# A change to a kernel

A Trainium2 kernel in raw Bass. Each change is traced through the code before it is run; then its result is given, and at the end why.

## The inputs

From the reference program:

~~~python
D_MODEL = 1024
BATCH = 1
SEQ = 256
DEPTH = 2
CHUNK = 64
N_MIXERS = 4
N_A = len(range(0, DEPTH, N_MIXERS))
N_B = len(range(1, DEPTH, N_MIXERS))
N_C = len(range(2, DEPTH, N_MIXERS))
N_D = len(range(3, DEPTH, N_MIXERS))
EPS = 1e-6
Q_BLOCK = 128
MLA_HEADS = 16
MLA_NOPE = 64
MLA_ROPE = 32
MLA_QK = MLA_NOPE + MLA_ROPE
MLA_V = 64
MLA_Q_RANK = 384
MLA_KV_RANK = 256
ROPE_BASE = 10000.0
ML_HEADS = 4
ML_QK = D_MODEL // 8
ML_V = D_MODEL // 4
GATE_CAP = 15.0
GLA_HEADS = 4
GLA_K = D_MODEL // 8
GLA_V = D_MODEL // 4
GLA_GATE_RANK = 16
GLA_TAU = 16.0
CONV_WIDTH = 31
D_FF = 4 * D_MODEL
N_A_LAYERS = DEPTH // 2
N_B_LAYERS = DEPTH - N_A_LAYERS
D_FF_2 = 2816
CONV_WIDTH_2 = 3
N_HEADS = 16
N_KV_GROUPS = 4
HEADS_PER_GROUP = N_HEADS // N_KV_GROUPS
HEAD_DIM = D_MODEL // N_HEADS
N_BRANCH = 3
CMP_BLOCK = 32
CMP_STRIDE = 16
CMP_HIDDEN = 2 * HEAD_DIM
SLC_BLOCK = 64
N_SELECT = 16
WINDOW = 512
N_BUCKETS = 32
MAX_EXACT = N_BUCKETS // 2
MAX_DISTANCE = 4096
NEG = -1e30
def setup_inputs(seed=0):
    out = dict(first_inputs(seed))
    for name, value in second_inputs(seed + 1).items():
        if name != "x":
            out[name + "_2"] = value
    return out
def setup_inputs(seed=0):
    import zlib
    import numpy as np
    out = dict(_drawn_inputs(seed))
    spreads = {}
    factors = {'norm_mix': 2.83,
     'mla_q_norm': 8.0,
     'mla_kv_norm': 8.0,
     'mla_q_gain': 8.0,
     'mla_k_gain': 8.0,
     'mlstm_head_norm': 6.938,
     'ffn1_norm_2': 8.0,
     'mix_norm_2': 3.63,
     'ffn2_norm_2': 21.486,
     'attn_q_norm_2': 27.336,
     'kv_norm_2': 26.603,
     'k_norm_2': 23.448,
     'cmp_pe_k_2': 106.845,
     'cmp_pe_v_2': 199.555,
     'rel_bias_2': 29.062}
    for name, (base, spread) in spreads.items():
        noise = np.random.default_rng([zlib.crc32(name.encode()), seed]).standard_normal(out[name].shape)
        drawn = base * np.exp(spread * noise) if base else spread * noise
        out[name] = __import__('jax').numpy.asarray(drawn.astype(out[name].dtype))
    for name, factor in factors.items():
        out[name] = (out[name] * factor).astype(out[name].dtype)
    return out
~~~

## The kernel

This version passes the check below. Parts that the changes do not touch are left out, as marked.

~~~python
from contextlib import ExitStack
import numpy as np
import concourse.bass as bass
from concourse import mybir
F32 = mybir.dt.float32
F32R = mybir.dt.float32r
ACT = mybir.ActivationFunctionType
ALU = mybir.AluOpType
AX_X = mybir.AxisListType.X
P = 128
S = 256
TB = S // P
D = 1024
KD = D // P
BLK = 8
TILE = BLK * P
RING = 4
# ... lines 18 to 21 left out
H, NOPE, ROPE, VD = 16, 64, 32, 64
QK = NOPE + ROPE
# ... lines 24 to 31 left out
G, HG, DH = 4, 4, 64
NC, CSTRIDE, CBLOCK = 15, 16, 32
NC0 = 7
BUCKETS = 32
STAGES = [
    ("dq", 3, 3), ("dkv", 2, 2), ("kr", 1, 1), ("uk", 2, 4), ("uq", 5, 6), ("uv", 2, 4), ("wo_a", 8, 8),
    ("up_0", 32, 32), ("down_0", 32, 8),
    ("mgate", 2, 2), ("mqk", 8, 8), ("mv", 8, 4), ("mo", 8, 4), ("wo_m", 8, 8),
# ... lines 40 to 46 stand in the diff
for _name, _tiles, _outs in STAGES:
    TILE0[_name], OUT0[_name] = N_TILES, N_OUTS
# ... lines 49 to 59 left out
COPIES = 16
CONST = {}
N_CONST = 0
for _name, _n in [("ident", P), ("blockdiag", P), ("causal", P), ("select", MH * P), ("onehot", 2 * S), ("cos", TB * ROPE),
                  ("sin", TB * ROPE), ("valid", TB), ("groups", G)]:
    CONST[_name] = N_CONST
# ... lines 66 to 91 left out
    at = CONST["onehot"]
# ... lines 93 to 96 left out
def build(nc, x_in, tiles, vecs, rows, consts, rel_bias, w1c_k, w1c_v, w2c_k, w2c_v, y_out):
    ctx = ExitStack()
    with ctx:
        def sb(name, shape, dt=F32):
            return ctx.enter_context(nc.sbuf_tensor(name, shape, dt))
        def sem(name):
            return ctx.enter_context(nc.semaphore(name))
        raw = [sb(f"raw{s}", [P, TILE]) for s in range(RING)]
# ... lines 105 to 113 stand in the diff
        con = sb("con", [P, N_CONST])
        ones = sb("ones", [P, P])
        eps = sb("eps", [P, 1])
        std = sb("std", [P, 64])
        rstd = sb("rstd", [P, 64])
        ssq = sb("ssq", [P, S])
        stdb = sb("stdb", [P, S])
        rb = sb("rb", [P, S])
# ... lines 122 to 129 left out
        with nc.sbuf_tensor("os", [P, KD * 2 * S], F32R) as os_:
            pass
        bias = sb("bias", [P, H * S])
        with nc.sbuf_tensor("w1c_all", [P, 2 * 16 * P], F32) as w1c_all:
            pass
        xs = sb("xs", [P, KD * 2 * S], F32R)
        sb("apart_h", [P, 128])
        with nc.sbuf_tensor("hs", [P, FF1 * 2 * S], F32R) as hs:
# ... lines 138 to 142 left out
        def bank(b, a=0, z=BANK, p=slice(None)):
            return psum[p, b * BANK + a:b * BANK + z]
        def const(name, a, z, p=slice(None)):
            at = CONST[name]
            return con[p, at + a:at + z]
        ident = const("ident", 0, P)
        STAT, RB = 4, 5
        tile_loaded = [sem(f"tile_loaded{s}") for s in range(RING)]
        hi_ready, lo_ready = sem("hi_ready"), sem("lo_ready")
        tile_done = sem("tile_done")
        out_read = sem("out_read")
        half_ready = sem("half_ready")
        vec_loaded, loaded = sem("vec_loaded"), sem("loaded")
        x_loaded = [sem(f"x_loaded{j}") for j in range(4)]
        n_gates = sem("n_gates")
        const_ready = sem("const_ready")
        ssq_ready = sem("ssq_ready")
        stat_done, std_ready = sem("stat_done"), sem("std_ready")
        sq_ready = sem("sq_ready")
        xhi_ready, xs_ready = sem("xhi_ready"), sem("xs_ready")
        hhi_ready, hs_ready = sem("hhi_ready"), sem("hs_ready")
        sil_ready = sem("sil_ready")
        x_ready = sem("x_ready")
        dve_step = sem("dve_step")
        stored = sem("stored")
# ... lines 168 to 174 stand in the diff
        a_pT, a_pTs, a_pv, a_o = (sem(f"a_{n}") for n in ("pT", "pTs", "pv", "o"))
        o_turn = {n: sem(f"turn_{n}") for n in ("o_a", "o_m", "o_n")}
        m_gates, m_tanh, m_rows, m_at, m_cols, m_floor, m_bcd, m_st, m_logw, m_exp, m_ptd = (
            sem(f"m_{n}") for n in ("gates", "tanh", "rows", "at", "cols", "floor", "bcd", "st", "logw", "exp", "ptd"))
        m_one_, m_num, m_hd, m_sqd, m_stdd, m_gated = (sem(f"m_{n}") for n in ("one", "num", "hd", "sqd", "stdd", "gated"))
        c_loaded, c_sqd, c_sum, c_std, c_bias, c_gelu, c_kc, c_kcsqd, c_kcss, c_kcstdd = (
            sem(f"c_{n}") for n in ("loaded", "sqd", "sum", "std", "bias", "gelu", "kc", "kcsqd", "kcss", "kcstdd"))
        c_flat_, c_swap, c_swapped = (sem(f"c_{n}") for n in ("flat", "swap", "swapped"))
        c_kn, c_kt, c_kT, c_hd, c_vcd, c_end = (sem(f"c_{n}") for n in ("kn", "kt", "kT", "hd", "vcd", "end"))
        n_gturn, n_sqd, n_sum, n_std_, n_root, n_scaled, n_turn, n_qTd, n_clog, n_cexp, n_cTs, n_co = (
            sem(f"n_{n}") for n in ("gturn", "sqd", "sum", "std", "root", "scaled", "turn", "qTd", "clog", "cexp", "cTs", "co"))
        n_s, n_log, n_exp, n_pT, n_pTd, n_pv, n_od, n_added, n_oo = (
            sem(f"n_{n}") for n in ("s", "log", "exp", "pT", "pTd", "pv", "od", "added", "oo"))
        half0, hid0, sil0, n_half, n_hid, n_sil = {}, {}, {}, 0, 0, 0
        SCALED = ["down_0", "down_1", "out_0", "out_1", "out_2", "out_3"]
        for name, _, outs in STAGES:
            half0[name], hid0[name], sil0[name] = n_half, n_hid, n_sil
            kind = name.split("_")[0]
            if kind == "up":
                n_half += outs
# ... lines 195 to 201 stand in the diff
                self.base, self.n = 0, 0
# ... lines 203 to 224 left out
        qkT = [part(14272 + 512 * j, 512) for j in range(2)]
# ... lines 226 to 237 left out
        ASQ = part(2048, KD * S)
# ... lines 239 to 268 left out
        w1c = [w1c_all[:, 16 * P * j:16 * P * (j + 1)] for j in range(2)]
        c_at = FF2 * 2 * S
# ... lines 271 to 277 stand in the diff
        c_r = part(c_at + 4880, 16)
        c_pe = part(c_at + 4896, 2)
        c_hid, c_kcsq, c_kcstd, c_kcr = ([part(c_at + 3840 + 64 * j, G * NC) for j in range(2)],
                                         *(part(c_at + 3840 + 64 * j, G * NC) for j in (2, 3, 4)))
# ... lines 282 to 286 left out
        n_ss = part(6304, TB * H)
# ... lines 288 to 294 stand in the diff
        n_mn, n_ri, n_sc = ([part(13504 + 16 * j + 4 * w, 4) for w in range(4)] for j in range(3))
        n_cl = [part(13568 + H * NC * tb, H * NC) for tb in range(TB)]
# ... lines 297 to 299 left out
        NEXT = dict(zip(RES, NORMS[2:]))
# ... lines 301 to 321 left out
        def out_bank(name, k):
# ... lines 323 to 328 left out
        block = ctx.enter_context(nc.Block())
# ... lines 330 to 355 left out
        def _(pool):
# ... lines 357 to 361 left out
            def take_lo(s, t):
                pool.wait_ge(hi_ready, t + 1)
                pool.tensor_tensor(w_lo[s][:, :], raw[s][:, :], w_hi[s][:, :].bitcast(F32), ALU.subtract).then_inc(lo_ready, 1)
            def stage(h, first):
                def cols(t, size):
                    return t.rearrange("p (t c) -> p t c", t=TB)[:, :, h * size:(h + 2) * size].rearrange("p t (h d) -> p t h d", h=2)
                def then(ins):
                    then.n += 1
                    ins.then_inc(pool_step, 1)
                    pool.wait_ge(pool_step, then.n)
# ... lines 372 to 374 left out
                gains = gq.unsqueeze(1).unsqueeze(1).to_broadcast([P, TB, 2, QK])
                pool.tensor_tensor(ks[:, :, :, 0:NOPE], cols(k_tok, NOPE), rk.to_broadcast([P, TB, 2, NOPE]), ALU.mult)
# ... lines 377 to 382 stand in the diff
            pool.wait_ge(a_keys, 1)
            for h in (0, 2):
                stage(h, h)
            pool.wait_ge(out_read, OUT0["uq"] + 6)
# ... lines 387 to 391 left out
            pool.wait_ge(lo_ready, POOL_TILES[1][0])
            for t in range(*POOL_TILES[1]):
                take_lo(t % RING, t)
            pool.wait_ge(lo_ready, POOL_TILES[2][0])
# ... lines 396 to 416 left out
        def _(act):
            def split(t, q=0):
                if isinstance(q, int) and t + RING * q >= N_TILES:
                    return
                s = t % RING
                act.wait_ge(tile_loaded[s], (q + (t // RING + 1)) * 16)
                if t >= RING:
                    act.wait_ge(tile_done, q * RING + (t + 1 - RING))
                act.activation(w_hi[s][:, :], raw[s][:, :], ACT.Copy).then_inc(hi_ready, 1)
# ... lines 426 to 435 left out
            def used(name, tiles_, first=0):
                for t in range(TILE0[name] + first, TILE0[name] + tiles_):
                    split(t + RING)
# ... lines 439 to 512 left out
            def mla():
# ... lines 514 to 527 left out
                def squares(n):
                    src = HEAD_SQ[n][0]
                    if n >= 3:
                        act.wait_ge(head_sum, n - 2)
                    act.activation(mscr[n % 3][:, 0:src.shape[-1]], src, ACT.Square).then_inc(head_sq, 1)
# ... lines 533 to 580 left out
            def mlstm():
# ... lines 582 to 598 left out
                def squares(h):
                    act.wait_ge(m_hd, h + 1)
                    for tb in range(TB):
                        n = len(squares.done)
                        if n:
                            act.wait_ge(m_sqd, n)
                        act.activation(m_sq, m_h[:, tb * D + h * MV:tb * D + (h + 1) * MV], ACT.Square,
                                       accum_out=m_ss[:, tb * MH + h:tb * MH + h + 1]).then_inc(m_sqd, 1)
                        squares.done.append((h, tb))
                squares.done = []
                def gates(g):
                    for tb in range(TB):
                        o = OUT0["mo"] + 2 * g + tb
                        act.wait_ge(tile_done, TILE0["mo"] + 4 * g + 4)
                        act.wait_ge(out_read, o)
                        act.activation(m_o[:, tb * D + g * 512:tb * D + (g + 1) * 512], bank(o % 4), ACT.Sigmoid,
                                       scale=rstd[:, tb:tb + 1]).then_inc(out_read, 1)
# ... lines 616 to 618 left out
                between = {("mv", 1): [floors, lambda: exps(0)], ("mv", 2): [lambda: exps(1)], ("mv", 3): [lambda: exps(2)],
                           ("mv", 4): [lambda: exps(3)], ("mo", 1): [lambda: squares(0)],
                           ("mo", 2): [lambda: squares(1), lambda: squares(2)], ("mo", 3): [lambda: squares(3), roots],
                           ("mo", 4): [lambda: gates(0)], ("mo", 5): [lambda: out_hi("o_m", range(3), VEC["head_norm"])],
                           ("mo", 6): [lambda: out_hi("o_m", [3], VEC["head_norm"])]}
# ... lines 624 to 631 left out
            def nsa_kv():
# ... lines 633 to 639 left out
                for o in range(4):
                    used("kvc", o + 1, o)
                    if o >= 2:
# ... lines 643 to 651 stand in the diff
            def compression_outputs():
                act.dma_start(w2c[0], w2c_k).then_inc(c_loaded, 16)
# ... lines 654 to 664 left out
            def compressed_hidden():
                act.wait_ge(c_bias, 1)
                for j in range(2):
                    act.activation(c_hid[j], bank(4, j * P, j * P + G * NC), ACT.Gelu_apprx_tanh, bias=c_pe[:, j:j + 1]).then_inc(c_gelu, 1)
            def compressed_squares():
                act.wait_ge(c_kc, 1)
                act.activation(c_kcsq, bank(6, 0, G * NC), ACT.Square).then_inc(c_kcsqd, 1)
            def compressed_roots():
                act.wait_ge(c_kcss, 1)
                act.activation(c_kcstd, bank(5, 64, 64 + G * NC), ACT.Sqrt, bias=eps[:, 0:1], scale=1.0 / DH).then_inc(c_kcstdd, 1)
# ... lines 675 to 682 stand in the diff
                    act.wait_ge(n_root, 1)
                    for tb in range(TB):
                        ins = act.activation(n_gate[:, tb * 3 * H:(tb + 1) * 3 * H], bank(7, tb * 3 * H, (tb + 1) * 3 * H), ACT.Exp,
                                             scale=n_nr[:, tb:tb + 1])
                    ins.then_inc(n_gates, 1)
                def squares(g):
                    if g:
                        act.wait_ge(n_sum, 2)
                    for tb in range(TB):
                        act.wait_ge(out_read, OUT0["nq"] + 2 * g + tb + 1)
                        act.activation(n_sq[:, tb * 512:(tb + 1) * 512], nq_tok[:, tb * D + g * 512:tb * D + (g + 1) * 512],
                                       ACT.Square).then_inc(n_sqd, 1)
# ... lines 695 to 698 left out
                def queries_turned(g):
                    act.wait_ge(n_turn, g + 1)
                    for b in range(2):
                        act.activation(n_qTa[:, (2 * g + b) * 512:(2 * g + b + 1) * 512], bank(4 + b), ACT.Copy).then_inc(n_qTd, 1)
# ... lines 703 to 719 left out
                def probs_turned(k, e):
# ... lines 721 to 723 left out
                    for br in range(2):
                        act.wait_ge(n_pT, 2 * h + br + 1)
# ... lines 726 to 741 stand in the diff
                    probs_turned(k, 0)
# ... lines 743 to 746 left out
                        compressed_exps(1)
# ... lines 748 to 754 stand in the diff
            act.wait_ge(const_ready, 3)
            for k in range(KD):
                act.wait_ge(x_loaded[k // 2], 16)
                split_x(hi_part(xs, k), x[:, k * S:(k + 1) * S], vec[:, VEC["mix_0"] + k:VEC["mix_0"] + k + 1])
# ... lines 759 to 761 left out
            for k in range(KD):
                if k == 4:
                    split(2)
                act.activation(ASQ[:, k * S:(k + 1) * S], x[:, k * S:(k + 1) * S], ACT.Square).then_inc(sq_ready, 1)
            mla()
            act.wait_ge(bias_done, 1)
            act.dma_start(bias_dram, bias_row[:, :].unsqueeze(1).broadcast_to((H, COPIES, 2 * S))).then_inc(bias_out, 16)
# ... lines 769 to 801 left out
        def _(dve):
            steps = Steps()
            def then(ins):
                dve.wait_ge(dve_step, steps.mark(ins))
            def hi_of(ap):
                return ap.bitcast(F32)
            def take_lo(t, q=0):
                if isinstance(q, int) and t + RING * q >= N_TILES:
                    return
                s = t % RING
                if isinstance(q, int) and t + RING * q in (first for first, _ in DVE_TILES if first):
                    dve.wait_ge(lo_ready, t + RING * q)
                dve.wait_ge(hi_ready, q * RING + (t + 1))
                dve.tensor_tensor(w_lo[s][:, :], raw[s][:, :], hi_of(w_hi[s][:, :]), ALU.subtract).then_inc(lo_ready, 1)
            def clear_sums(name):
                dve.memset(ssq[:, :], 0.0).then_inc(ssq_ready, 1)
# ... lines 818 to 837 left out
            def plain(name, outs, dst, p=slice(None), lo=False, between=None):
                for o in range(outs):
                    dve.wait_ge(tile_done, TILE0[name] + o + 1)
                    dve.tensor_tensor(dst(o), bank((OUT0[name] + o) % 4, 0, S, p), rb[p, :], ALU.mult).then_inc(out_read, 1)
                    if lo:
# ... lines 843 to 852 stand in the diff
                    for t in range(tiles_(o - 1) if o else 0, tiles_(o) - 1):
                        take_lo(TILE0[name] + t + RING)
                        each(t)
                    dve.wait_ge(tile_done, TILE0[name] + tiles_(o))
                    src = bank((OUT0[name] + o) % 4)
                    if len(d.shape) == 3:
                        src = src.rearrange("p (n d) -> p n d", d=DH)
                    dve.tensor_scalar(d, src, rstd[:, col + o % 2:col + o % 2 + 1], None, ALU.mult).then_inc(out_read, 1)
                    if o + 1 == outs or tiles_(o + 1) > tiles_(o):
                        take_lo(TILE0[name] + tiles_(o) - 1 + RING)
                        each(tiles_(o) - 1)
            def residual_one(name):
                t0, o0, norm_ = TILE0[name], OUT0[name], NEXT[name]
                if name != "cout":
                    dve.wait_ge(lo_ready, t0 + RING)
                for o in range(KD):
                    xo = x[:, o * S:(o + 1) * S]
                    dve.wait_ge(tile_done, t0 + o + 1)
                    dve.tensor_tensor(xo, bank((o0 + o) % 4, 0, S), xo, ALU.add).then_inc(out_read, 1)
# ... lines 872 to 878 left out
            def residual(name, per):
                t0, o0 = TILE0[name], OUT0[name]
                x0 = KD * SCALED.index(name)
                def four(i):
                    for u in range(4):
# ... lines 884 to 892 left out
                        if name in NEXT:
                            chunk = i * (8 * S) + u * 2 * S
                            norm_ = NEXT[name]
# ... lines 896 to 981 left out
            def mla():
# ... lines 983 to 990 left out
                dve.wait_ge(sq_ready, SQ0["cq"] + 1)
                first, second = (ASQ[:, 0:2 * KQ * S].rearrange("p (k s) -> p k s", s=KQ * S)[:, :, n * S:(n + 1) * S] for n in range(2))
                then(dve.tensor_tensor(first, first, second, ALU.add))
                dve.tensor_tensor(ASQ[:, 0:S], ASQ[:, 0:S], ASQ[:, 2 * S:3 * S], ALU.add).then_inc(cq_added, 1)
                for t in range(TILE0["uq"], TILE0["uq"] + 2):
                    take_lo(t)
                dve.wait_ge(loaded, 16 * 3)
# ... lines 998 to 1006 stand in the diff
                    src, d, first = HEAD_SQ[n]
                    w = src.shape[-1]
                    dve.wait_ge(head_sq, n + 1)
                    dve.tensor_reduce(ss[:, first:first + w // d], mscr[n % 3][:, 0:w].rearrange("p (n d) -> p n d", d=d), AX_X, ALU.add)\
                       .then_inc(head_sum, 1)
                def up_kv(name, dst, g):
                    for tb in range(TB):
                        last = {"uk": 1 + g, "uv": 1 + g, "uq": (2, 3, 5)[g]}[name]
                        dve.wait_ge(tile_done, TILE0[name] + last)
# ... lines 1016 to 1023 left out
                dve.wait_ge(a_rope, 1)
# ... lines 1025 to 1129 left out
                        dve.wait_ge(tile_done, TILE0["mv"] + 4 * g + 4)
                        dve.tensor_scalar(v4[:, tb, 2 * g:2 * g + 2, 0:MV], bank((OUT0["mv"] + 2 * g + tb) % 4).rearrange("p (h c) -> p h c", h=2),
                                          rstd[:, tb:tb + 1], None, ALU.mult).then_inc(out_read, 1)
# ... lines 1133 to 1173 left out
            def nsa_kv():
# ... lines 1175 to 1185 left out
                for tb in range(TB):
                    dve.wait_ge(c_sqd, tb + 1)
# ... lines 1188 to 1204 stand in the diff
                kn3 = kn_tok.rearrange("p (n d) -> p n d", d=DH)
                then(dve.tensor_tensor(kn3, kn3, c_r.unsqueeze(2).to_broadcast([P, 16, DH]), ALU.mult))
                gains = row[:, ROW["ks"]:ROW["ks"] + 2 * DH].rearrange("p (b d) -> p b d", b=2)
                then(dve.tensor_tensor(gains, gains, row[:, ROW["nq"]:ROW["nq"] + DH].unsqueeze(1).to_broadcast([P, 2, DH]), ALU.mult))
# ... lines 1209 to 1222 left out
            def compressed():
# ... lines 1224 to 1229 left out
                for e in range(2):
                    rows = slice(e * DH, (e + 1) * DH)
# ... lines 1232 to 1240 left out
            def nsa():
# ... lines 1242 to 1245 left out
                def gates():
                    dve.wait_ge(n_gates, 1)
                    then(dve.tensor_scalar(n_gate, n_gate, 1.0, None, ALU.add))
                    then(dve.reciprocal(n_gate, n_gate))
                def evacuate(g):
                    for tb in range(TB):
                        dve.wait_ge(tile_done, TILE0["nq"] + 4 * g + 4)
                        dve.tensor_scalar(nq_tok[:, tb * D + g * 512:tb * D + (g + 1) * 512], bank((OUT0["nq"] + 2 * g + tb) % 4),
                                          n_nr8[:, tb:tb + 1], None, ALU.mult).then_inc(out_read, 1)
# ... lines 1255 to 1301 left out
                def logits(k, e):
                    h = 2 * k + e
                    dve.wait_ge(n_s, h + 1)
                    if k >= 2:
                        dve.wait_ge(n_exp, h - 3)
                    for tb, (a, z) in enumerate([(0, P), (P, 3 * P)]):
                        table = bias[:, h * S + (P if tb == 0 else 0):(h + 1) * S]
                        for br in range(2):
                            m = 2 * tb + br
                            ins = dve.tensor_tensor_reduce(out=n_l[h % 4][:, br * 384 + a:br * 384 + z], in0=bank(n_bank[2 * e + br], a, z), in1=table,
                                                           scale=1.0, scalar=3.0e38, op0=ALU.add, op1=ALU.min,
                                                           accum_out=n_mn[h % 4][:, m:m + 1])
                    ins.then_inc(n_log, 1)
                def outputs(k, e):
# ... lines 1316 to 1322 left out
                    if h >= 4:
# ... lines 1324 to 1330 stand in the diff
                dve.memset(n_cpT, 0.0)
# ... lines 1332 to 1345 stand in the diff
                        logits(k + 1, 0)
                        dve.wait_ge(n_s, 2 * k + 4)
# ... lines 1348 to 1356 left out
                    if k + 1 < PAIRS:
# ... lines 1358 to 1363 stand in the diff
                outputs(PAIRS - 1, 0)
# ... lines 1365 to 1367 left out
            for k in range(KD):
                g = VEC["mix_0"] + k
                rest_x(lo_part(xs, k), x[:, k * S:(k + 1) * S], vec[:, g:g + 1], hi_part(xs, k), k + 1)
# ... lines 1371 to 1383 stand in the diff
            residual_one("wo_a")
# ... lines 1385 to 1413 left out
        def _(pe):
            def odd_matmul(b=7):
                pe.matmul(bank(b, 448, 508), const("blockdiag", 0, P), ones[:, 0:60], start=True, stop=True)
            def narrow_product(out_bank, lhs, k, src, first, last, inside=None):
                s, c = lhs
                x_hi, x_lo = src[:, k * 2 * S:k * 2 * S + S], src[:, k * 2 * S + S:(k + 1) * 2 * S]
                out = bank(out_bank, 0, S)
                pe.matmul(out, w_hi[s][:, c:c + P], x_hi, start=first, stop=False)
                pe.matmul(out, w_hi[s][:, c:c + P], x_lo, start=False, stop=False)
                if inside:
                    inside()
                return pe.matmul(out, w_lo[s][:, c:c + P], x_hi, start=False, stop=last)
# ... lines 1426 to 1442 left out
            def feature(name, outs, xs_name, src=xs, norm_=None, between=None, norm_at=0, inside=None):
# ... lines 1444 to 1517 left out
            def token_major(name, groups, chunks, k0=0, xs_name=None, src=xs, norm_=None, between=None):
                t0, o0 = TILE0[name], OUT0[name]
                for n in range(groups * chunks):
                    g, c = divmod(n, chunks)
                    s, col = (t0 + n // 2) % RING, n % 2 * 512
                    pe.wait_ge(lo_ready, t0 + n // 2 + 1)
                    if c == 0:
                        pe.wait_ge(out_read, o0 + 2 * g + 1 - 3)
                    if xs_name and g == 0:
                        pe.wait_ge(xs_ready, XS0[xs_name] + 1 + ((k0 + c + KKV) % (KQ + KKV) if xs_name == "cq" else k0 + c))
                    for tb in range(TB):
                        x_hi, x_lo = (src[:, (k0 + c) * 2 * S + part_ * S + tb * P:][:, 0:P] for part_ in range(2))
                        out = bank((o0 + 2 * g + tb) % 4)
                        pe.matmul(out, x_hi, w_hi[s][:, col:col + 512], start=c == 0, stop=False)
                        pe.matmul(out, x_hi, w_lo[s][:, col:col + 512], start=False, stop=False)
                        ins = pe.matmul(out, x_lo, w_hi[s][:, col:col + 512], start=False, stop=c == chunks - 1)
                    if n % 2 == 1 or n == groups * chunks - 1:
                        ins.then_inc(tile_done, 1)
                    if norm_ and n == chunks // 2:
                        sums(norm_)
                    if between and n in between:
                        between[n]()
            def turn_narrow(name, width):
                pe.wait_ge(out_read, OUT0[name] + 1)
                f = fsum[OUT0[name] % 4][0:width, :]
                for tb in range(TB):
                    ins = pe.transpose(bank(7, tb * width, (tb + 1) * width), f[:, tb * P:(tb + 1) * P], const("ident", 0, width, slice(0, width)))
                return ins
            def turn_outputs(name, src, ready, chunks=range(KD)):
                pe.wait_ge(*ready)
                for k in chunks:
# ... lines 1549 to 1553 left out
                        pe.wait_ge(xs_ready, XS0[name] + k - 2)
                    for tb in range(TB):
# ... lines 1556 to 1562 stand in the diff
                pe.matmul(bank(6, 0, 2 * S, slice(0, H)), relb[:, :], const("onehot", 0, 2 * S, slice(0, BUCKETS + 1)), start=True, stop=True)\
                  .then_inc(row_ready, 1)
                token_major("uk", 2, KKV, KQ, "cq", os_, "cq", {0: lambda: turn_narrow("kr", ROPE).then_inc(a_rope, 1)})
                token_major("uq", 3, KQ, 0, "cq", os_)
                token_major("uv", 2, KKV, KQ, None, os_)
                def turn(i, u):
# ... lines 1569 to 1572 left out
                    for n, src in enumerate((q_st, k_st)):
                        src = src[u // 2].rearrange("p (t h d) -> p t h d", t=TB, h=2)
                        for tb in range(TB):
                            at_ = (n * TB + tb) * P
# ... lines 1577 to 1600 left out
                    pe.matmul(bank(b, P, P + VD + 1), pT[:, 2 * P:3 * P], v[1], start=False, stop=True).then_inc(a_pv, 1)
                pe.wait_ge(out_read, OUT0["uv"] + 2)
# ... lines 1603 to 1609 stand in the diff
                warm(8, 6)
                turn_probs(0, 0)
# ... lines 1612 to 1666 left out
            def swap_rows(o):
                pe.wait_ge(c_flat_, o + 1)
                if o >= 2:
                    pe.wait_ge(c_swapped, o - 1)
                pe.matmul(bank(6 + o % 2, 0, S), c_turned_rows, c_flat[o], start=True, stop=True).then_inc(c_swap, 1)
            def keys_turned():
                pe.wait_ge(c_kn, 1)
                pe.wait_ge(c_swapped, 4)
# ... lines 1675 to 1679 left out
            def compress():
                pe.wait_ge(c_loaded, 16 * 10)
                pe.wait_ge(out_read, OUT0["kvc"] + 4)
# ... lines 1683 to 1689 stand in the diff
                pe.wait_ge(c_gelu, 1)
                pe.wait_ge(c_kT, 2)
                pe.matmul(bank(6, 0, G * NC), w2c[0], c_hid[0], start=True, stop=True).then_inc(c_kc, 1)
                pe.wait_ge(c_gelu, 2)
                pe.matmul(bank(7, 0, DH, slice(0, G * NC)), c_hid[1], w2c[1][:, 0:DH], start=True, stop=True).then_inc(c_vcd, 1)
            def compressed_sums():
                pe.wait_ge(c_kcsqd, 1)
                pe.matmul(bank(5, 64, 64 + G * NC), const("blockdiag", 0, P), c_kcsq, start=True, stop=True).then_inc(c_kcss, 1)
            def nsa():
                def turn_queries(g):
                    pe.wait_ge(n_scaled, 2 * g + 2)
                    if g:
                        pe.wait_ge(n_pTd, 8)
                    for j in range(4):
                        for tb in range(TB):
                            col = j % 2 * S + tb * P
                            ins = pe.transpose(bank(4 + j // 2, col, col + P), nq_tok[:, tb * D + (4 * g + j) * P:][:, 0:P], ident)
                    ins.then_inc(n_turn, 1)
                def compressed_scores(g):
                    for j in range(4):
                        for tb in range(TB):
                            at_ = (4 * g + j) * S + tb * P
# ... lines 1712 to 1724 left out
                def score(k, e, br, q0, q1, k1, at_):
                    rows = slice(e * DH, (e + 1) * DH)
                    key0 = (br * 2 + k % 2) * S
                    return pe.matmul(bank(n_bank[2 * e + br], at_, at_ + k1), n_qTa[rows, k * S + q0:k * S + q1],
                                     kT[rows, key0:key0 + k1], start=True, stop=True)
                BLOCKS = [(br, *block) for br in range(2) for block in ((0, P, P, 0), (P, S, S, P))]
# ... lines 1731 to 1758 left out
                def values(k, e):
# ... lines 1760 to 1765 left out
                    for tb, blocks in enumerate((((0, 0),), ((1, 0), (2, 1)))):
                        for br in range(2):
                            at_ = (2 * tb + br) * P
                            for n, (block, sb_) in enumerate(blocks):
                                first_v = ((sb_ * 2 + br) * G + w) * (DH + 1)
# ... lines 1771 to 1790 stand in the diff
                    if k + 1 < PAIRS:
                        scores(k + 1)
                    if k == 2:
                        turn_queries(1)
# ... lines 1795 to 1814 left out
            def warm(n, b=7):
                for _ in range(n):
                    pe.matmul(bank(b, 0, P), ones[:, :], ones[:, :], start=True, stop=True)
# ... lines 1818 to 1848 left out
def token_tiles(w):
    k, g = w.shape[0] // P, w.shape[1] // 512
    out = np.zeros((-(-k * g // 2) * 2, P, 512), np.float32)
    out[:k * g] = w.reshape(k, P, g, 512).transpose(2, 0, 1, 3).reshape(k * g, P, 512)
    return out.reshape(-1, 2, P, 512).transpose(0, 2, 1, 3).reshape(-1, P, TILE)
# ... lines 1854 to 1863 left out
def kernel(**inputs):
# ... lines 1865 to 1867 left out
    heads = np.array([g * HG + hg for hg in range(HG) for g in range(G)])
# ... lines 1869 to 1873 left out
    wq = a["attn_w_q_2"][0]
# ... lines 1875 to 1880 left out
    stream = [
# ... lines 1882 to 1886 left out
        token_tiles(m_in[:, mqk:mqk + MH * MV]), token_tiles(m_in[:, mqk + MH * MV:]), feature_tiles(a["mlstm_w_o"][0]),
        feature_tiles(mlp1[1]), feature_tiles(mlp2[1]),
        glu[0], out[0], feature_tiles(interleave(w_cin[:, D:2 * D], w_cin[:, 2 * D:], w_cin[:, :D])),
# ... lines 1890 to 1897 stand in the diff
    assert tiles.shape[0] == N_TILES
    vecs = np.zeros((P, N_VEC), np.float32)
    def put(name, v):
        v = v.reshape(-1, min(P, v.shape[-1])).T
# ... lines 1902 to 1911 left out
    rows = np.concatenate([a["mla_q_gain"][0], a["mla_k_gain"][0], a["attn_q_norm_2"][0], a["k_norm_2"][1], a["k_norm_2"][2]])
# ... lines 1913 to 1924 left out
~~~

## The check

Each version is built for the chip and then run in the instruction-level simulator with its race detector on. The run must end, and the outputs must be finite and agree with the reference within bounds. A version can fail by a data race, a semaphore race, a deadlock, NaN or inf, wrong values, a read of memory that it has not written, or a refusal by the build. The simulator fills memory that was never written with NaN and refuses most reads of bytes that still belong to an earlier tile.

## Change 1, to the kernel above

~~~diff
--- before.py
+++ after.py
@@ -40,7 +40,7 @@
     ("up_1", 32, 32), ("down_1", 32, 8),
     ("glu_0", 44, 44), ("out_0", 24, 8), ("cin", 24, 24), ("cout", 8, 8), ("glu_1", 44, 44), ("out_1", 24, 8),
     ("kv", 8, 4), ("kvc", 4, 4), ("glu_2", 44, 44), ("out_2", 24, 8),
-    ("ngate", 1, 1), ("nq", 8, 4), ("wo_n", 8, 8), ("glu_3", 44, 44), ("out_3", 24, 8),
+    ("nq", 8, 4), ("ngate", 1, 1), ("wo_n", 8, 8), ("glu_3", 44, 44), ("out_3", 24, 8),
 ]
 TILE0, OUT0 = {}, {}
 N_TILES = N_OUTS = 0
@@ -105,9 +105,8 @@
         w_hi = [sb(f"w_hi{s}", [P, TILE], F32R) for s in range(RING)]
         w_lo = [sb(f"w_lo{s}", [P, TILE], F32R) for s in range(RING)]
         x = sb("x", [P, KD * S])
-        half = [sb(f"half{s}", [P, S]) for s in range(4)]
-        fsum = [sb(f"fsum{s}", [P, S]) for s in range(4)]
-        sq = [sb(f"sq{s}", [P, S]) for s in range(4)]
+        scratch = sb("scratch", [P, 12 * S])
+        half, fsum, sq = ([scratch[:, (4 * j + s) * S:(4 * j + s + 1) * S] for s in range(4)] for j in range(3))
         sil = [sb(f"sil{s}", [P, S]) for s in range(2)]
         vec = sb("vec", [P, N_VEC])
         row = sb("row", [P, N_ROW])
@@ -168,7 +167,7 @@
         row_ready = sem("row_ready")
         bias_done, bias_out, bias_in = sem("bias_done"), sem("bias_out"), sem("bias_in")
         head_sq, head_sum, head_std = sem("head_sq"), sem("head_sum"), sem("head_std")
-        head_k, a_mask, a_rope = sem("head_k"), sem("a_mask"), sem("a_rope")
+        head_k, a_mask, a_rows, a_rope = sem("head_k"), sem("a_mask"), sem("a_rows"), sem("a_rope")
         cq_added = sem("cq_added")
         a_keys, pool_step = sem("a_keys"), sem("pool_step")
         a_st, a_turn, a_qkT, a_s, a_max, a_exp = (sem(f"a_{n}") for n in ("st", "turn", "qkT", "s", "max", "exp"))
@@ -195,7 +194,7 @@
             n_hid += {"up": outs, "glu": outs // 2, "cin": outs // 3}.get(kind, 0)
             n_sil += {"glu": outs // 2}.get(kind, 0)
         RES = [n for n, _, _ in STAGES if n.split("_")[0] in ("wo", "down", "out", "cout")]
-        POOL_TILES = [(TILE0["uq"] + 2, TILE0["wo_a"] + RING), (TILE0["mv"] + RING, TILE0["wo_m"] + RING), (TILE0["ngate"] + RING, TILE0["wo_n"] + RING)]
+        POOL_TILES = [(TILE0["uq"] + 2, TILE0["wo_a"] + RING), (TILE0["mv"] + RING, TILE0["wo_m"] + RING), (TILE0["nq"] + RING, TILE0["wo_n"] + RING)]
         DVE_TILES = [(0, POOL_TILES[0][0]), (POOL_TILES[0][1], POOL_TILES[1][0]), (POOL_TILES[1][1], POOL_TILES[2][0]), (POOL_TILES[2][1], N_TILES)]
         class Steps:
             def __init__(self):
@@ -271,7 +270,11 @@
         w2c = [part(c_at + P * j, P) for j in range(2)]
         c_dup = [part(c_at + 256 + (G + 1) * S * j, (G + 1) * S) for j in range(2)]
         kn_tok = part(c_at + 2816, TB * 2 * G * DH)
+        STEPS = CSTRIDE // 2
+        c_blk = [t[:, 0:STEPS * (G + 1) * CSTRIDE].rearrange("p (n g c) -> p n g c", n=STEPS, g=G + 1) for t in c_dup]
         c_flat = [part(c_at - 1024 + S * o, S) for o in range(4)]
+        def by_step(ap, odd):
+            return ap.rearrange("p (c n o) -> p n c o", n=STEPS, o=2)[:, :, :, odd]
         c_turned_rows = part(c_at - 1024 - P, P)
         c_sq = [part(c_at + 3840 + 512 * j, 512) for j in range(2)]
         c_ss = part(c_at + 4864, 16)
@@ -288,7 +291,7 @@
         n_qTa = part(6336, 2 * D)
         n_br = [part(14720 + S * j, S) for j in range(4)]
         n_nr, n_nr8 = (part(16000 + 32 * j, TB) for j in range(2))
-        n_l = [w1c_all[:, 768 * j:768 * (j + 1)] for j in range(4)]
+        n_l = [scratch[:, 8 * S * j:8 * S * j + 768] for j in range(2)] + [w1c_all[:, 768 * j:768 * (j + 1)] for j in range(2)]
         n_oc = w1c_all[:, 3072:3072 + TB * 512]
         n_p = [part(10432 + 768 * j, 768) for j in range(2)]
         n_pTs = [part(11968 + 768 * j, 768) for j in range(2)] + [part(8896 + 768 * j, 768) for j in range(2)]
@@ -377,6 +380,10 @@
                 pool.tensor_tensor(ks[:, :, :, NOPE:QK], kr3.to_broadcast([P, TB, 2, ROPE]), rk.to_broadcast([P, TB, 2, ROPE]), ALU.mult)
                 then(pool.tensor_tensor(qs, cols(q_tok, QK), gains, ALU.mult))
                 rotate(pool, then, qs[:, :, :, NOPE:QK], 2).then_inc(a_st, 1)
+            pool.wait_ge(loaded, 16 * 3)
+            for j in range(2):
+                pool.tensor_copy(qkT[j][QK:QK + TB, :], const("onehot", 0, 2 * S, slice(QK, QK + TB))).then_inc(a_rows, 1)
+                pool.wait_ge(a_rows, j + 1)
             pool.wait_ge(lo_ready, POOL_TILES[0][0])
             for t in range(POOL_TILES[0][0], TILE0["wo_a"]):
                 take_lo(t % RING, t)
@@ -643,9 +650,9 @@
                         other_rows(o - 2)
             def other_rows(o):
                 act.wait_ge(c_swap, o + 1)
-                dup, g = c_dup[o // 2], 2 * (o % 2)
-                act.activation(dup[0:DH, (g + 1) * S:(g + 2) * S], bank(6 + o % 2, 0, S, slice(0, DH)), ACT.Copy)
-                act.activation(dup[DH:P, g * S:(g + 1) * S - 1], bank(6 + o % 2, 1, S, slice(DH, P)), ACT.Copy).then_inc(c_swapped, 1)
+                blk, g = c_blk[o // 2], 2 * (o % 2)
+                act.activation(blk[0:DH, :, g + 1], by_step(bank(6 + o % 2, 0, S, slice(0, DH)), 0), ACT.Copy)
+                act.activation(blk[DH:P, :, g], by_step(bank(6 + o % 2, 0, S, slice(DH, P)), 1), ACT.Copy).then_inc(c_swapped, 1)
             def compression_weights(n):
                 j, c = divmod(4 * n, CBLOCK // 2)
                 act.dma_start(w1c[j][:, c * P:(c + 4) * P], (w1c_k, w1c_v)[j][:, c * P:(c + 4) * P]).then_inc(c_loaded, 16)
@@ -675,8 +682,7 @@
             def nsa():
                 t0 = TILE0["nq"]
                 root("mid_1")
-                used("ngate", 1)
-                for t in range(t0, t0 + 4):
+                for t in range(t0, t0 + 3):
                     split(t + RING)
                 def gates():
                     act.wait_ge(n_gturn, 1)
@@ -726,16 +732,18 @@
                         act.activation(n_pTs[h % 4][:, br * 384:(br + 1) * 384], bank(4 + br, 0, 384), ACT.Copy).then_inc(n_pTd, 1)
                 squares(0)
                 roots(0)
+                split(t0 + 3 + RING)
                 split(t0 + 4 + RING)
                 queries_turned(0)
                 split(t0 + 5 + RING)
+                split(t0 + 6 + RING)
                 squares(1)
                 roots(1)
                 act.preload_act_table(ACT.Exp)
                 exps(0, 0)
-                gates()
                 compressed_exps(0)
                 exps(0, 1)
+                gates()
                 for k in range(PAIRS):
                     if k == 2:
                         queries_turned(1)
@@ -748,7 +756,7 @@
                     if k + 1 < PAIRS:
                         exps(k + 1, 1)
                     if k < 2:
-                        split(t0 + 6 + k + RING)
+                        split(t0 + 7 + k + RING)
                 out_hi("o_n")
             act.preload_act_table(ACT.Copy)
             act.wait_ge(vec_loaded, 16)
@@ -843,10 +851,10 @@
                         take_lo(TILE0[name] + o + RING)
                     if between and o in between:
                         between[o]()
-            def narrow(name, width):
+            def narrow(name, width, out_bank=None):
                 b = OUT0[name] % 4
                 dve.wait_ge(tile_done, TILE0[name] + 1)
-                dve.tensor_copy(fsum[b][0:width, :], bank(b, 0, S, slice(0, width))).then_inc(out_read, 1)
+                dve.tensor_copy(fsum[b][0:width, :], bank(out_bank or b, 0, S, slice(0, width))).then_inc(out_read, 1)
             def token_major(name, outs, dst, tiles_, col=0, each=lambda t: None):
                 for o in range(outs):
                     d = dst(o)
@@ -998,9 +1006,6 @@
                 then(dve.tensor_tensor(gq[:, 0:NOPE], gq[:, 0:NOPE], gk[:, 0:NOPE], ALU.mult))
                 dve.wait_ge(row_ready, 1)
                 dve.tensor_scalar(bias_row[:, :], bank(6, 0, 2 * S, slice(0, H)), -1.0, None, ALU.mult).then_inc(bias_done, 1)
-                at_ = CONST["onehot"]
-                for j in range(2):
-                    dve.tensor_copy(qkT[j][QK:QK + TB, :], con[QK:QK + TB, at_:at_ + 2 * S]).then_inc(a_mask, 1)
                 dve.memset(v3[:, :, VD:], 1.0).then_inc(a_mask, 1)
                 norm("cq")
                 def head_sums(n):
@@ -1188,17 +1193,18 @@
                     dve.tensor_reduce(c_ss[:, tb * 8:(tb + 1) * 8], c_sq[tb].rearrange("p (n d) -> p n d", d=DH), AX_X, ALU.add)\
                        .then_inc(c_sum, 1)
                 for j, pe_at in enumerate((VEC["pe_k"], VEC["pe_v"])):
-                    then(dve.memset(c_dup[j][:, G * S:], 0.0))
-                    dve.tensor_copy(c_dup[j][:, G * S:G * S + CBLOCK:2], vec[:, pe_at:pe_at + CBLOCK // 2])
+                    then(dve.memset(c_blk[j][:, :, G], 0.0))
+                    dve.tensor_copy(c_blk[j][:, :, G, 0:2], vec[:, pe_at:pe_at + CBLOCK // 2].rearrange("p (a n) -> p n a", a=2))
                 for o in range(4):
                     b = (OUT0["kvc"] + o) % 4
-                    dup, g = c_dup[o // 2], 2 * (o % 2)
+                    blk, g = c_blk[o // 2], 2 * (o % 2)
                     dve.wait_ge(tile_done, TILE0["kvc"] + o + 1)
                     dve.tensor_tensor(c_flat[o], bank(b, 0, S), rb[:, :], ALU.mult).then_inc(c_flat_, 1)
                     take_lo(TILE0["kvc"] + o + RING)
-                    dve.tensor_tensor(dup[0:DH, g * S:(g + 1) * S], bank(b, 0, S, slice(0, DH)), rb[0:DH, :], ALU.mult)
-                    dve.tensor_tensor(dup[DH:P, (g + 1) * S:(g + 2) * S - 1], bank(b, 1, S, slice(DH, P)), rb[DH:P, 1:S], ALU.mult)\
-                       .then_inc(out_read, 1)
+                    for e, own in enumerate((g, g + 1)):
+                        rows = slice(e * DH, (e + 1) * DH)
+                        ins = dve.tensor_tensor(blk[rows, :, own], by_step(bank(b, 0, S, rows), e), by_step(rb[rows, :], e), ALU.mult)
+                    ins.then_inc(out_read, 1)
             def keys():
                 dve.wait_ge(c_std, 1)
                 then(dve.reciprocal(c_r, std[:, 8:8 + 16]))
@@ -1324,7 +1330,6 @@
                         dve.wait_ge(n_added, h - 3)
                     dve.tensor_tensor(n_br[h % 4].rearrange("p (n d) -> p n d", d=DH), pv[:, :, 0:DH],
                                       sc.unsqueeze(2).to_broadcast([P, 4, DH]), ALU.mult).then_inc(n_od, 1)
-                narrow("ngate", 3 * H)
                 dve.tensor_scalar(n_nr, rstd[:, 0:TB], -1.0, None, ALU.mult).then_inc(n_root, 1)
                 then(dve.tensor_scalar(n_nr8, rstd[:, 0:TB], -DH ** -0.5, None, ALU.mult))
                 dve.memset(n_cl[0], 0.0)
@@ -1332,14 +1337,14 @@
                 evacuate(0)
                 query_sums(0)
                 query_scales(0)
+                dve.wait_ge(bias_in, 16 * (P // COPIES))
                 evacuate(1)
+                logits(0, 0)
                 query_sums(1)
-                dve.wait_ge(bias_in, 16 * (P // COPIES))
-                logits(0, 0)
+                narrow("ngate", 3 * H, 6)
                 dve.wait_ge(n_s, 2)
                 compressed_logits(0)
                 logits(0, 1)
-                gates()
                 query_scales(1)
                 for k in range(PAIRS):
                     if k + 1 < PAIRS:
@@ -1358,6 +1363,8 @@
                         logits(k + 1, 1)
                     if k:
                         outputs(k - 1, 1)
+                    if k == 0:
+                        gates()
                     if k % 4 == 0:
                         compressed_scales(k // 4)
                 out_lo("o_n", range(2))
@@ -1371,13 +1378,16 @@
                 if k == 1:
                     take_lo(0)
             take_lo(1)
-            clear_sums("mix_0")
-            for k in range(KD):
-                dve.wait_ge(sq_ready, k + 1)
-                dve.wait_ge(ssq_ready, k + 1)
-                dve.tensor_tensor(ssq[:, :], ssq[:, :], ASQ[:, k * S:(k + 1) * S], ALU.add).then_inc(ssq_ready, 1)
-                if k == 4:
-                    take_lo(2)
+            def squares(chunks, others, out=None):
+                a, b = (ASQ[:, r[0] * S:r[1] * S] for r in (chunks, others))
+                return dve.tensor_tensor(a if out is None else out, a, b, ALU.add)
+            dve.wait_ge(sq_ready, 4)
+            then(squares((0, 2), (2, 4)))
+            take_lo(2)
+            dve.wait_ge(sq_ready, KD)
+            then(squares((4, 6), (6, 8)))
+            then(squares((0, 2), (4, 6)))
+            squares((0, 1), (1, 2), ssq[:, :]).then_inc(ssq_ready, KD + 1)
             take_lo(3)
             norm("mix_0")
             mla()
@@ -1556,7 +1566,7 @@
                         ins = pe.transpose(bank(out_bank(name, k), tb * P, (tb + 1) * P), src[:, tb * D + k * P:tb * D + (k + 1) * P], ident)
                     ins.then_inc(o_turn[name], 1)
             def mla():
-                feature("dq", 3, "mix_0", norm_="mix_0", norm_at=1)
+                feature("dq", 3, "mix_0", norm_="mix_0", norm_at=2)
                 feature("dkv", 2, "mix_0")
                 feature("kr", 1, "mix_0")
                 pe.wait_ge(loaded, 16 * 3)
@@ -1603,7 +1613,8 @@
                 turn(0, 0)
                 turn(0, 1)
                 pe.wait_ge(out_read, OUT0["uv"] + 4)
-                pe.wait_ge(a_mask, 3)
+                pe.wait_ge(a_mask, 1)
+                pe.wait_ge(a_rows, 2)
                 scores(0, 0)
                 turn(0, 2)
                 scores(0, 1)
@@ -1683,7 +1694,7 @@
                 for j in range(2):
                     for n in range(CBLOCK // 2):
                         w = w1c[j][:, n * P:(n + 1) * P]
-                        blk = c_dup[j].rearrange("p (g s) -> p g s", g=G + 1)[:, :, 2 * n:2 * n + CSTRIDE * (NC - 1) + 1:CSTRIDE]
+                        blk = c_blk[j][:, n % STEPS, :, n // STEPS:n // STEPS + NC]
                         ins = pe.matmul(bank(4, j * P, j * P + (G + 1) * NC), w, blk, start=n == 0, stop=n == CBLOCK // 2 - 1)
                 ins.then_inc(c_hd, 1)
             def compressed():
@@ -1771,20 +1782,26 @@
                                 ins = pe.matmul(bank(6 + e, at_, at_ + P), n_pTs[h % 4][:, br * 384 + block * P:br * 384 + (block + 1) * P],
                                                 vtok[:, first_v:first_v + P], start=n == 0, stop=n == len(blocks) - 1)
                     ins.then_inc(n_pv, 1)
-                feature("ngate", 1, "mid_1", norm_="mid_1")
+                def first_scores(e):
+                    for block in BLOCKS:
+                        ins = score(0, e, *block)
+                    ins.then_inc(n_s, 1)
+                def gate_product():
+                    t = TILE0["ngate"]
+                    pe.wait_ge(lo_ready, t + 1)
+                    for k in range(KD):
+                        ins = narrow_product(6, (t % RING, k * P), k, xs, k == 0, k == KD - 1)
+                    ins.then_inc(tile_done, 1)
+                token_major("nq", 2, KD, xs_name="mid_1", norm_="mid_1", between={13: lambda: turn_queries(0)})
                 pe.wait_ge(c_end, 2)
-                token_major("nq", 2, KD, between={3: lambda: turn_narrow("ngate", 3 * H).then_inc(n_gturn, 1),
-                                                  13: lambda: turn_queries(0)})
                 pe.wait_ge(n_qTd, 2)
-                for block in BLOCKS:
-                    ins = score(0, 0, *block)
-                ins.then_inc(n_s, 1)
+                first_scores(0)
+                gate_product()
                 pe.wait_ge(out_read, OUT0["nq"] + 4)
                 compressed_scores(0)
-                for block in BLOCKS:
-                    ins = score(0, 1, *block)
-                ins.then_inc(n_s, 1)
-                warm(12, 6)
+                first_scores(1)
+                turn_narrow("ngate", 3 * H).then_inc(n_gturn, 1)
+                warm(8, 5)
                 for k in range(PAIRS):
                     if k == 0:
                         turn_probs(0, 0)
@@ -1890,8 +1907,8 @@
         feature_tiles(a["conv_w_out_2"][0]), glu[1], out[1],
         token_tiles(kv[:, 1:, :, :, :].transpose(0, 2, 1, 3, 4).reshape(D, -1)),
         feature_tiles(kv[:, 0].reshape(D, -1)), glu[2], out[2],
+        token_tiles(wq[:, :H * DH].reshape(D, H, DH)[:, heads].reshape(D, -1)),
         narrow_tile(wq[:, H * DH:].reshape(D, H, 3)[:, heads].reshape(D, -1)),
-        token_tiles(wq[:, :H * DH].reshape(D, H, DH)[:, heads].reshape(D, -1)),
         feature_tiles(a["attn_w_o_2"][0].reshape(H, DH, D)[heads].reshape(D, D)), glu[3], out[3],
     ]
     tiles = np.concatenate(stream)
~~~

### Trace

1. The diff, hunk by hunk.
- STAGES puts `nq` before `ngate`. The POOL_TILES start is now taken from `nq`.
- `half`, `fsum` and `sq` become views of `scratch`, and `n_l[0:2]` moves there.
- New semaphore `a_rows`: Pool writes `qkT` rows 96..97, DVE no longer does, and `a_mask` drops to 1.
- `c_blk` and `by_step` replace the flat `c_dup` layout in `other_rows`, the kvc evacuation, the pe columns and `compress`.
- ACT `nsa`: the splits and `gates` move.
- DVE `narrow` gets `out_bank`; DVE `nsa` is reordered.
- The mix_0 square sum becomes a tree; `norm_at=2`.
- PE: `gate_product` in bank 6, a later gate turn in bank 7, `warm(8, 5)`. The host tile order is swapped.

2. Stage numbers. Summing STAGES gives TILE0 433 and OUT0 330 for `nq`, 441 and 334 for `ngate`, 442 and 335 for `wo_n`. The Pool start was 433+4 from `ngate` and is 433+4 from `nq`, so 437 stays. `tiles` now lists the `wq` tokens, then the narrow tile, which matches.

3. Does PE's count follow? `token_major("nq")` has n=0..15 and increments `tile_done` at odd n, giving 441. `gate_product` increments to 442. `narrow` waits for 442. DVE's `out_read` goes 331, 332 (g=0), 333, 334 (g=1), then 335 for narrow; `turn_narrow` waits for 335. Both use `fsum[334 % 4 = 2]`. The counts agree.

4. ACT splits: 437..439, then 440, 441, 442, 443, then 444 and 445 at k=0 and 1. Split(440) needs `tile_done` 437, the end of g=0. Split(442) needs 439 (n=11). Split(443) needs 440 (n=13, incremented before the `between` call). Turn_queries(0) at n=13 needs `n_scaled` 2, which comes from DVE after evacuate(0) and from ACT roots(0), both earlier in their streams. Tiles 440 and 441 are split before queries_turned(0). No cycle appears.

5. DVE tail: evacuate(1) at 441, logits(0,0) needing `n_s` 1, query_sums(1), narrow at 442. PE gives first_scores(0) after `n_qTd` 2, then the gate product, then waits `out_read` 334. Evacuate(1) needs only 441. ACT squares(1) needs 334. ACT exps(0,0) needs the first logits. DVE gates at k=0 needs `n_gates`, which ACT issues before its loop after exps(0,1), and exps(0,1) needs logits(0,1), which DVE did before. It closes. The moved `bias_in` wait preceded logits before; its issuer is left out, and nothing printed ties it to evacuate(1).

6. Is first_scores(0) safe in its banks? nq g=0 now uses banks 2 and 3, and g=1 uses 0 and 1. Before, g=0 used 3 and 0. The score precedes the 334 wait, so `n_bank[0:2]` has to name the banks of g=0. The definition of `n_bank` is left out; it may follow OUT0. Nothing printed shows a conflict, but this remains a real exposure.

7. Bank 6: `gate_product` follows `c_end` 2. DVE's narrow reads it, and PE's `turn_narrow` waits for `out_read` 335 before anything else can go there; compressed_scores(0) comes between. The passing code ran `warm(12, 6)` right after those scores while DVE could be reading them, so they are not in bank 6. The same reasoning applies to bank 7: the old ACT gate read was unordered with them. `warm(8, 5)` meets ACT's bank 5 read, which `n_qTd` 2 has ended.

8. Bank 7: ACT's gates reads it after exps(0,1). PE's values(0,1) writes bank 6+1=7, and needs the transposed probabilities of head 1, which ACT copies in the loop after gates. The stream order on ACT closes that one. The compressed transposition's bank is left out; if it were 7 with a wait on `n_cexp` alone it would now be unordered. No printed line says so.

9. `scratch`: n_l[0] is columns 0..767 (half 0..2), n_l[1] is 2048..2815 (sq 0..2), and `fsum` is 1024..2047. They are disjoint from the live gate copy. The total of 12·S is the same as three times four tensors. n_l[2:4] covers w1c_all 0..1535, below `n_oc` at 3072. The first logits follow the nq products, well after out_2's use of sq. The ring wait `n_exp` h-3 still covers reuse by four.

10. `c_blk`: 8·5·16=640 columns fit in 1280. Token s=16c+2n+o. Before, product n read s=2n+16c for c=0..14, with the lower half at s+1. Now step n%8 and columns n//8..n//8+14 give s=16(c+n//8)+2(n%8), the same token. For n=0: s=0,16..224. For n=9: step 1, c from 1, s=18. For n=15: step 7, columns 1..15, s=30..254. The upper half takes o=0 and the lower o=1, in both the own and the swapped writes. The largest column index is 15, which is written. The pe group holds vec[a·8+n] at c=a, so its column 0 reads entry n.

11. Does each c_blk byte get a writer? Group g has its upper half from DVE and its lower from `other_rows`; g+1 has the reverse. The zeroed G group is fenced by `then` before the copy. `out_read` increments on the second tensor_tensor of the pair, in DVE's strict FIFO. Operands start at partitions 0 or 64 alike.

12. Pool's `tensor_copy` reads `con` and writes `qkT`, both SBUF, so the Trainium skill's ban on GpSimd in PSUM is not touched. It waits for `loaded` 48, as the DVE copy did. PE waits `a_rows` 2 and `a_mask` 1 (only the v3 memset increments it now). Both copies have their own increment and wait.

13. Square tree: chunks 0,1 += 2,3 after `sq_ready` 4; 4,5 += 6,7 after 8; then 0,1 += 4,5; then ssq = 0+1. Each is fenced by `then`. The final `then_inc(ssq_ready, KD + 1)` adds 9, equal to the old 1+8. The Trainium skill overview says compute semaphores step by 1, while its increment page gives no refusal; the total stays right. take_lo(2) needs ACT's split(2) at k=4, which does not wait on DVE's sum. With `norm_at=2`, dq has three outputs, so the sums are still emitted, and PE needs tile 2 only.

14. `gate_product` reads `xs`, which still holds mid_1, and lays tile 441 out as k·P, eight chunks in 1024 columns. The gate's scale `n_nr` is written by DVE before `n_root`.

15. Weighing: no certain fault on the printed lines. The riskiest new access is the gate path through banks 6 and 7, closed by `turn_narrow`'s wait on `out_read` 335 and by ACT's order of gates before probs_turned. Residual risk sits in the unprinted `n_bank` and compressed-turn bank. A pass is the forecast.

Verdict before the run: it passes the check (chance of passing: 73 in 100).

### Result

The version passed the check.

## Why change 1 passed

A near version failed with a data race:

~~~text
RaceCondition: Serialization hazard (Pool instruction with Q7 core 0 reading SBUF partitions 96-111 then Pool instruction with Q7 core 6 reading SBUF partitions 96-111): the earlier instruction is Pool instruction #9 and engine Pool is only synchronized with Pool instructions through #7 when the current instruction issues; two Q7 cores both reading, or both writing, the same 16 SBUF partitions at the same time can corrupt data and hang the Pool engine (seen on trn2 hardware). Make the Pool engine wait for the earlier instruction's completion before it issues the current one.
Earlier instruction:
[cut]
~~~

From that version to this one:

~~~diff
--- before.py
+++ after.py
@@ -168,5 +168,5 @@
         bias_done, bias_out, bias_in = sem("bias_done"), sem("bias_out"), sem("bias_in")
         head_sq, head_sum, head_std = sem("head_sq"), sem("head_sum"), sem("head_std")
-        head_k, a_mask, a_rope = sem("head_k"), sem("a_mask"), sem("a_rope")
+        head_k, a_mask, a_rows, a_rope = sem("head_k"), sem("a_mask"), sem("a_rows"), sem("a_rope")
         cq_added = sem("cq_added")
         a_keys, pool_step = sem("a_keys"), sem("pool_step")
@@ -383,5 +383,6 @@
             pool.wait_ge(loaded, 16 * 3)
             for j in range(2):
-                pool.tensor_copy(qkT[j][QK:QK + TB, :], const("onehot", 0, 2 * S, slice(QK, QK + TB))).then_inc(a_mask, 1)
+                pool.tensor_copy(qkT[j][QK:QK + TB, :], const("onehot", 0, 2 * S, slice(QK, QK + TB))).then_inc(a_rows, 1)
+                pool.wait_ge(a_rows, j + 1)
             pool.wait_ge(lo_ready, POOL_TILES[0][0])
             for t in range(POOL_TILES[0][0], TILE0["wo_a"]):
@@ -1613,5 +1614,6 @@
                 turn(0, 1)
                 pe.wait_ge(out_read, OUT0["uv"] + 4)
-                pe.wait_ge(a_mask, 3)
+                pe.wait_ge(a_mask, 1)
+                pe.wait_ge(a_rows, 2)
                 scores(0, 0)
                 turn(0, 2)
~~~

The place most likely to break is Pool's two new copies. `QK` is 96, so `pool.tensor_copy(qkT[j][QK:QK + TB, :], ...)` starts at partition 96, and its Q7 core 0 reads partitions 96-111. `take_lo` follows on Pool over all 128 partitions, where core 6 has 96-111. Without a wait on the copy's completion, nothing makes core 0 finish it before core 6 starts `take_lo`.

`pool.wait_ge(a_rows, j + 1)` after each copy keeps it right: Pool holds until that copy has completed.

The near version had the same copies without that wait. Its message names core 0, then core 6, both reading 96-111, with Pool synchronized only through #7 and the earlier instruction being #9. The pair is likely the second copy and the first `take_lo`. The `lo_ready` wait between them counts earlier tiles, which DVE takes, so it does not cover the copy.

The new semaphore has Pool as its only incrementer. `a_mask` was also raised by DVE's memset of `v3`, so a Pool wait on it for `j + 1` could be met by either. PE now waits for `a_mask` 1 and `a_rows` 2.

The deciding rule comes from the message. The Trainium skill's GPSIMD page supports it: consecutive Pool instructions are not a barrier between cores.

The trace in hindsight. A sentence is false: step 13 says that each addition of the square tree is fenced by `then`, but the last one, into `ssq`, is not. It carries the `ssq_ready` increment instead, and the forecast does not turn on it. Step 12 reached the deciding lines, recording that "Both copies have their own increment and wait". It tested the operands' memory and PE's counts, and did not ask which cores serve a start of 96 or what `take_lo` does next. Step 15 then ranked the gate path through banks 6 and 7 as riskiest, and the near version's fault lay elsewhere.

Recounted, 433, 330, 437, 441, 442 and 335 hold, and so does the 640-column block.

Steps 5 to 8 and 13 rested partly on left-out lines: the issuer behind `bias_in`, `n_bank`, the compressed banks and `feature`. "has to name the banks of g=0" in step 6 was a guess. The simulator pass settles those doubts for this check; a chip run is not run.

To carry over. When a compute instruction with a non-zero start partition is added to Pool, count its Q7 cores from that start and check that Pool waits for its completion, by a wait or an explicit drain, before a neighbouring Pool instruction puts another core on the same 16 partitions, both reading or both writing.
